# A change to a kernel

A Trainium2 kernel in Tile for eight cores. Each change is traced through the code before it is run; then its result is given, and at the end why.

## The inputs

From the reference program:

~~~python
D_MODEL = 2048
BATCH = 1
SEQ = 512
DEPTH = 1
EPS = 1e-6
D_MIX = 2 * D_MODEL
CONV_K = 4
CHUNK = 128
SSD_WIDTH = D_MIX // 2
SSD_HEAD_DIM = 64
SSD_HEADS = SSD_WIDTH // SSD_HEAD_DIM
SSD_GROUPS = 8
SSD_STATE = 128
SSD_XBC = SSD_WIDTH + 2 * SSD_GROUPS * SSD_STATE
LRU_WIDTH = D_MIX // 4
LRU_BLOCKS = 16
LRU_BLOCK = LRU_WIDTH // LRU_BLOCKS
LRU_C = 8.0
MLSTM_WIDTH = D_MIX // 4
MLSTM_HEADS = 4
MLSTM_HEAD_DIM = MLSTM_WIDTH // MLSTM_HEADS
MLSTM_QKV_BLOCK = 4
MLSTM_NBLK = MLSTM_WIDTH // MLSTM_QKV_BLOCK
MLSTM_KSCALE = MLSTM_HEAD_DIM ** -0.5
D_FF = ((8 * D_MODEL + 3 * 256 - 1) // (3 * 256)) * 256
IN_SIZES = (SSD_WIDTH, SSD_XBC, SSD_HEADS, LRU_WIDTH, LRU_WIDTH, MLSTM_WIDTH, MLSTM_WIDTH)
D_IN = sum(IN_SIZES)
IN_SPLITS = [sum(IN_SIZES[:i + 1]) for i in range(len(IN_SIZES) - 1)]
kernel_name = "hymba_ssd_rglru_mlstm_hybrid"
_first_inputs = setup_float32
_narrow_inputs = setup_float32
~~~

The reference program's inputs, by name, type and shape, before any split over the cores:

~~~text
x: bfloat16 [1, 512, 2048]
norm1_w: bfloat16 [1, 2048]
w_in: bfloat16 [1, 2048, 10272]
ssd_conv_w: bfloat16 [1, 4, 4096]
ssd_conv_b: bfloat16 [1, 4096]
ssd_dt_bias: bfloat16 [1, 32]
ssd_a_log: bfloat16 [1, 32]
ssd_d: bfloat16 [1, 32]
ssd_norm_w: bfloat16 [1, 2048]
lru_conv_w: bfloat16 [1, 4, 1024]
lru_conv_b: bfloat16 [1, 1024]
lru_w_a: bfloat16 [1, 16, 64, 64]
lru_b_a: bfloat16 [1, 1024]
lru_w_x: bfloat16 [1, 16, 64, 64]
lru_b_x: bfloat16 [1, 1024]
lru_lambda: bfloat16 [1, 1024]
ml_conv_w: bfloat16 [1, 4, 1024]
ml_conv_b: bfloat16 [1, 1024]
ml_w_q: bfloat16 [1, 256, 4, 4]
ml_w_k: bfloat16 [1, 256, 4, 4]
ml_w_v: bfloat16 [1, 256, 4, 4]
ml_w_if: bfloat16 [1, 3072, 8]
ml_b_if: bfloat16 [1, 8]
ml_norm_w: bfloat16 [1, 1024]
w_out: bfloat16 [1, 4096, 2048]
norm2_w: bfloat16 [1, 2048]
w_gate_up: bfloat16 [1, 2048, 11264]
w_down: bfloat16 [1, 5632, 2048]
norm_f_w: bfloat16 [2048]
~~~

## The kernel

This version passes the check below. Parts that the changes do not touch are left out, as marked.

~~~python
import numpy as np
from concourse import mybir
import concourse.bass as bass
BF = mybir.dt.bfloat16
F32 = mybir.dt.float32
AF = mybir.ActivationFunctionType
ALU = mybir.AluOpType
AX = mybir.AxisListType
ALL = [list(range(8))]
C8 = ("core_a", "core_b", "hbm")
EPS = 1e-6
def input_shard_spec():
# ... lines 13 to 30 left out
def kernel(tc, ins, outs):
    nc = tc.nc
    out = outs[0]
    V, S, G, T = nc.vector, nc.scalar, nc.gpsimd, nc.tensor
    I = {k: v for k, v in ins.items()}
# ... lines 36 to 43 left out
    mix = mes.enter_context(tc.tile_pool(name="mix", bufs=1))
    def ps():
        return pp.tile([128, 512], F32, name="ps", tag="ps")
    def psb():
        return pp.tile([128, 1024], BF, name="psb", tag="ps")
    def new(shape, dt, name, tag=None):
        return pool.tile(shape, dt, name=name, tag=tag or name)
    def mnew(shape, dt, name, tag=None, bufs=None):
        return mix.tile(shape, dt, name=name, tag=tag or name, bufs=bufs)
# ... lines 53 to 59 stand in the diff
        tc.add_manual_dep(dma.ins, ins.ins.name, mybir.DependencyInfo(mybir.DependencyClass.Sync, mybir.DependencyReason.DATA), reason="pace")
    ident = new([128, 128], BF, "ident")
    G.memset(ident[:], 1.0)
    G.affine_select(out=ident[:], in_=ident[:], pattern=[[1, 128]], compare_op=ALU.is_equal, fill=0.0, base=0, channel_multiplier=-1)
    onesb = new([128, 128], BF, "onesb")
    V.memset(onesb[:], 1.0)
    onesf = new([128, 128], F32, "onesf")
    V.memset(onesf[:], 1.0)
# ... lines 68 to 70 left out
    nstg = new([16, 128], BF, "nstg")
    S.dma_start(out=nstg[:], in_=I["norm1_w"][0].rearrange("(k p) -> k p", p=128))
    xr = new([128, 4, 2048], BF, "xr", tag="R32")
    xv = x.rearrange("(c p) d -> p c d", p=128)
    nc.sync.dma_start(out=xr[:, :, 0:512], in_=xv[:, :, 0:512])
    pid = nc.sync.partition_id()
    p1 = (pid // 2) * 2 + 1 - pid % 2
    wi1 = new([128, 16, 704], BF, "wi1", tag="BIG1")
    wil = new([128, 16, 128], BF, "wil")
    wiz = new([128, 16, 256], BF, "wiz", tag="BIG2")
    wig = new([128, 16, 256], BF, "wig", tag="BIG3")
    wdtp = new([128, 16, 4], BF, "wdtp")
    def ldw(dst, src, mul, n, ks=slice(0, 16)):
        return nc.sync.dma_start(out=dst, in_=w_in[:, ks, bass.ds(pid * mul + src, n)])
    def ldx(q):
        nc.sync.dma_start(out=xr[:, :, 512 * q:512 * q + 512], in_=xv[:, :, 512 * q:512 * q + 512])
    ldx(1)
    ldw(wi1[:, 0:8, 0:128], 8224, 128, 128, slice(0, 8))
    ldx(2)
# ... lines 90 to 95 stand in the diff
    def lds(row, n, src):
        D(out=stg[row:row + n, :], in_=src)
# ... lines 98 to 108 stand in the diff
    lds(51, 1, ssb[:, bass.ds(pid * 128 + 3072, 128)])
    lds(26, 4, ssc[:, bass.ds(pid * 256, 128)])
    lds(30, 4, ssc[:, bass.ds(pid * 256 + 128, 128)])
# ... lines 112 to 118 stand in the diff
    bif = I["ml_b_if"]
# ... lines 120 to 137 stand in the diff
    bdm = mnew([128, 32, 4], BF, "bdm")
    G.memset(bdm[:], 1.0)
    G.affine_select(out=bdm[:], in_=bdm[:], pattern=[[-4, 32], [0, 4]], compare_op=ALU.is_ge, fill=0.0, base=0, channel_multiplier=1)
    G.affine_select(out=bdm[:], in_=bdm[:], pattern=[[4, 32], [0, 4]], compare_op=ALU.is_ge, fill=0.0, base=3, channel_multiplier=-1)
    upf = new([128, 128], F32, "upf")
# ... lines 143 to 148 stand in the diff
            G.dma_start(out=dcolb[64 * hh:64 * hh + 64, j:j + 1],
                        in_=I["ssd_d"][0:1, 2 * j + hh:2 * j + hh + 1].broadcast_to([64, 1]))
    lwa = mnew([128, 128], BF, "lwa")
    lwx = mnew([128, 128], BF, "lwx")
    G.memset(lwa[:], 0.0)
    G.memset(lwx[:], 0.0)
# ... lines 155 to 160 stand in the diff
    wguv = I["w_gate_up"][0].rearrange("(r j p) n -> p j r n", j=2, p=128)
    def ldg(dst, j):
        ds_ = []
        for u in range(2):
            ds_.append(D(out=dst[:, :, 640 * u:640 * u + 640], in_=wguv[:, j, :, bass.ds(pid * 704 + 5632 * u, 640)]))
        for u in range(2):
            ds_.append(D(out=dst[:, :, 1280 + 64 * u:1344 + 64 * u], in_=wguv[:, j, :, bass.ds(pid * 704 + 5632 * u + 640, 64)]))
        return ds_
# ... lines 169 to 175 stand in the diff
        G.memset(hl[:], 0.0)
        V.tensor_copy(hb_[:, 0:n], src)
        V.tensor_copy(hl[:, 0:n], hb_[:, 0:n])
        V.tensor_tensor(hl[:, 32:32 + n], src, hl[:, 0:n], ALU.subtract)
        p = ps()
        T.transpose(p[0:64, 0:128], hl[:], identf[:])
        r = pool.tile([64, 128], BF, name="rows", tag="rows", bufs=1)
        V.tensor_copy(r[:], p[0:64, 0:128])
        return r
    def rowbc(src, dgt):
        V.tensor_tensor(dgt[:].rearrange("p (c t) -> p c t", c=4), identf[:].unsqueeze(1).broadcast_to([128, 4, 128]),
                        src.unsqueeze(2).broadcast_to([128, 4, 128]), ALU.mult)
        p = ps()
        T.matmul(p[:], onesf[:], dgt[:], start=True, stop=True)
        return p
    def rowbcb(src, dgt):
        for c in range(4):
            V.tensor_scalar(dgt[:, 128 * c:128 * c + 128], ident[:], src[:, c:c + 1], None, ALU.mult)
        p = ps()
        T.matmul(p[:], onesb[:], dgt[:], start=True, stop=True)
        return p
    xT = new([128, 16, 512], BF, "xT", tag="XT")
    ssq = new([128, 4, 4], F32, "ssq")
    PE, DV, AC = mybir.EngineType.PE, mybir.EngineType.DVE, mybir.EngineType.Activation
    rs = new([128, 4], F32, "rs")
    hbf = new([128, 16], F32, "hbf")
    aneg = new([128, 4], F32, "aneg")
    sp = new([128, 8], F32, "sp")
# ... lines 204 to 210 stand in the diff
    hq = mnew([128, 2, 128], BF, "hq")
    gw = mnew([128, 2, 16], BF, "gw")
    def mmk(acc, w, ks):
        for k in ks:
            T.matmul(acc[:], w[:, k, :], xT[:, k, :], start=(k == 0), stop=(k == 15))
    def diags(name, eng):
        for i in range(4):
# ... lines 218 to 274 stand in the diff
        p = ps()
        mmk(p, w, range(16))
        return p
    def vconv(src, wc, bc):
        acc = fslot("cacc")
        V.tensor_scalar(acc[:], src[:, 4:516], cols[:, wc + 3:wc + 4], cols[:, bc:bc + 1], ALU.mult, ALU.add)
        for kk in range(3):
            V.scalar_tensor_tensor(acc[:], src[:, 1 + kk:513 + kk], cols[:, wc + kk:wc + kk + 1], acc[:], ALU.mult, ALU.add)
        return acc
    def conv(src, name):
        p = ps()
        for kk in range(4):
            T.matmul(p[:], cw[:, cwi[name] + kk, :], src[:, 1 + kk:513 + kk], start=(kk == 0), stop=(kk == 3))
        return p
    def cumsum(src, n, name):
        p = ps()
        for c in range(4):
            for c2 in range(c + 1):
                T.matmul(p[:, n * c:n * c + n], upf[:] if c2 == c else onesf[:], src[:, c2, :],
                         start=(c2 == 0), stop=(c2 == c))
        t = new([128, 4 * n], F32, name)
        V.tensor_copy(t[:], p[:, 0:4 * n])
        return t
    bank = {0: (0, 0), 1: (1, 0), 3: (1, 384), 2: (2, 0)}
    off = {0: 0, 1: 512, 3: 896, 2: 1024}
    spans = [(0, 0, 512), (1, 512, 512), (2, 1024, 256)]
    def scores(lhs, rhs, nk):
        banks = [ps(), ps(), ps()]
        for j in range(4):
            b, o = bank[j]
            w = 512 - 128 * j
            for n in range(nk):
                T.matmul(banks[b][:, o:o + w], lhs(n)[:, 128 * j:128 * j + 128], rhs(n)[:, 128 * j:512], start=(n == 0), stop=(n == nk - 1))
        return banks
    def colsum(dst, src, last):
        for c in range(4):
# ... lines 311 to 317 stand in the diff
            n = cc.remote_dma_broadcast_einops(dst, src, remote_sem=sem, repeat=PAT)
            cc.wait_inc(sem, n, acquire=[dst])
# ... lines 320 to 358 stand in the diff
            T.matmul(pg[:, 16 * c:16 * c + 16], mx[:, 4 + 128 * c:132 + 128 * c], gw[:, 1, :], start=False, stop=True)
        gmine = mnew([128, 8, 8], F32, "gmine")
# ... lines 361 to 415 stand in the diff
            V.tensor_reduce(vs[:, n:n + 1], wq4[:, 3 * n + 2, :], AX.X, ALU.add)
# ... lines 417 to 471 stand in the diff
            for i in range(2):
                c = 2 * half + i
# ... lines 474 to 500 stand in the diff
            banks = [ps(), ps(), ps()]
            e = mnew([128, 1280], BF, "E", bufs=2)
            for j in (0, 1, 3, 2):
                b, o = bank[j]
                for c in range(j, 4):
                    v = banks[b][:, o + 128 * (c - j):o + 128 * (c - j) + 128]
                    T.matmul(v, sel[:, 4 * c + h, :], csrows[:], start=True, stop=(c > j))
# ... lines 508 to 511 left out
            V.tensor_tensor(prs[h][:], e[:], sc[:], ALU.mult)
        def headB(h):
            jt, hh = h // 2, h % 2
            if hh == 0:
                py[jt] = ps()
            y = py[jt][64 * hh:64 * hh + 64]
            for j in range(4):
# ... lines 519 to 531 stand in the diff
                T.matmul(pn[m][:, 128 * j:512], vv[:, j, 128 * m:128 * m + 128], prm[:, off[j]:off[j] + 512 - 128 * j], start=(j == 0), stop=(j == 3))
        pd = ps()
        for c in range(4):
            for j in range(c + 1):
                T.matmul(pd[:, c:c + 1], prm[:, off[j] + 128 * (c - j):off[j] + 128 * (c - j) + 128], onesb[:, 0:1], start=(j == 0), stop=(j == c))
        mst = new([128, 4, 4], F32, "mst")
        V.scalar_tensor_tensor(mst[:, 0, :], pd[:, 0:4], -1.0, en[:], ALU.mult, ALU.max)
        V.tensor_tensor(mst[:, 0, :], pd[:, 0:4], mst[:, 0, :], ALU.max)
        V.scalar_tensor_tensor(mst[:, 1, :], mst[:, 0, :], EPS, mst[:, 0, :], ALU.mult, ALU.mult)
        sqm = [bslot("sqm"), bslot("sqm")]
        for m in range(2):
# ... lines 543 to 550 stand in the diff
                T.matmul(pvv[:, 4 * m + c:4 * m + c + 1], sqm[m][:, 128 * c:128 * c + 128], onesb[:, 0:1], start=True, stop=True)
# ... lines 552 to 558 stand in the diff
        S.activation(lth[:], lt[0][:], AF.Tanh, scale=sp[:, 3:4], bias=sp[:, 3:4])
        la2 = fslot("la2")
# ... lines 561 to 621 stand in the diff
                if first:
                    T.matmul(ph[j][:], ident[:], xoT[:, j, :], start=True, stop=False)
# ... lines 624 to 632 stand in the diff
                T.matmul(pv[:, 4 * j + c:4 * j + c + 1], sqs[j][:, 128 * c:128 * c + 128], onesb[:, 0:1], start=True, stop=True)
        V.tensor_scalar(mst[:, 3, :], pv[:, 0:4], 1.0 / 256, EPS, ALU.mult, ALU.add)
        V.scalar_tensor_tensor(mst[:, 3, :], pv[:, 4:8], 1.0 / 256, mst[:, 3, :], ALU.mult, ALU.add)
        rpow(mst[:, 3, :])
        pyr = rowbcb(mst[:, 3, :], bslot("dgb"))
        for j in range(2):
# ... lines 639 to 647 stand in the diff
        return ffn.tile(shape, dt, name=name, tag=name, bufs=bufs)
    hwA = new([128, 8, 512], BF, "hwA", tag="XT")
    hwB = new([128, 8, 520], BF, "hwB", tag="MX")
    hT = new([128, 2, 512], BF, "hT")
    with tc.collective(replica_groups=ALL, shared_outs=[hwA[:], hwB[:]], sems=2) as cc:
        sems = cc.sems
        def ag(dst, src, sem):
            n = cc.remote_dma_broadcast_einops(dst, src, remote_sem=sem, repeat="R p f -> S p R f")
            cc.wait_inc(sem, n, acquire=[dst])
# ... lines 657 to 659 left out
        for j in range(2):
            V.tensor_scalar(hw[j][:, 0:512], ph[j][:], cols[:, 16 + j:17 + j], None, ALU.mult)
            if j == 0:
                ag(hwA[:], hw[0][:], sems[0])
# ... lines 664 to 669 left out
        ag(hwB[:], hw[1][:], sems[1])
# ... lines 671 to 678 left out
        after(nc.sync.dma_start(out=wd[:, 5 * r:5 * r + 5, :], in_=wdv[r, 0:640, :].rearrange("(j p) n -> p j n", p=128)), stred)
    after(nc.sync.dma_start(out=wdt, in_=wdv[:, 640:704, :].rearrange("r p n -> p r n")), stred)
# ... lines 681 to 685 left out
    def ag(cc, dst, src, sem):
        n = cc.remote_dma_broadcast_einops(dst, src, remote_sem=sem, repeat="R p f -> S p R f")
        cc.wait_inc(sem, n, acquire=[dst])
# ... lines 689 to 692 left out
    with tc.collective(replica_groups=ALL, shared_outs=[a[:] for a in acts] + [actt], sems=6) as cc:
        def finish_ff(f, pgt, pup):
# ... lines 695 to 703 left out
            ag(cc, acts[f][:] if f < 5 else actt[0:64], a[0:n], cc.sems[f])
        first = [(ps(), ps()) for _ in range(3)]
# ... lines 706 to 736 left out
    with tc.collective(replica_groups=ALL, shared_outs=[fin[:]], sems=4) as cc:
        for c in range(4):
# ... lines 739 to 750 left out
            ag(cc, fin[:, c], fo[:], cc.sems[c])
# ... lines 752 to 759 left out
~~~

## The check

Each version is built for the chip and then run in the instruction-level simulator with its race detector on. The run must end, and the outputs must be finite and agree with the reference within bounds. A version can fail by a data race, a semaphore race, a deadlock, NaN or inf, wrong values, a read of memory that it has not written, or a refusal by the build. The simulator fills memory that was never written with NaN and refuses most reads of bytes that still belong to an earlier tile. Tile gives a tile its slot at its first write; tiles of one tag take their slots in the order in which the code first writes them, while other ready work may be reordered; a deadlock over slots is found when the kernel is built.

## Change 1, to the kernel above

~~~diff
--- before.py
+++ after.py
@@ -53,7 +53,7 @@
     def t512(dt, name):
         return mix.tile([128, 512], F32, name=name, tag="f", bufs=8)
     def fslot(name):
-        return mix.tile([128, 512], F32, name=name, tag="f", bufs=9)
+        return mix.tile([128, 512], F32, name=name, tag="f", bufs=8)
     def bslot(name):
         return mix.tile([128, 512], BF, name=name, tag="b", bufs=6)
     def after(dma, ins):
@@ -90,6 +90,7 @@
     ldx(3)
     ldw(wi1[:, 8:16, 0:128], 8224, 128, 128, slice(8, 16))
     ldw(wdtp[:], 6144, 4, 4)
+    stg0 = new([8, 128], BF, "stg0")
     stg = new([64, 128], BF, "stg")
     mlc, ssc, mlb, ssb = I["ml_conv_w"][0], I["ssd_conv_w"][0], I["ml_conv_b"], I["ssd_conv_b"]
     D = nc.sync.dma_start
@@ -98,11 +99,15 @@
     wq4 = mnew([128, 6, 4], BF, "wq4")
     wif = mnew([128, 3, 8], BF, "wif")
     hb = new([128, 16], BF, "hb")
-    lds(18, 4, mlc[:, bass.ds(pid * 128, 128)])
-    lds(46, 1, mlb[:, bass.ds(pid * 128, 128)])
+    S.dma_start(out=hb[:, 0:4], in_=I["ssd_dt_bias"][0:1, :].broadcast_to([128, 4]))
+    S.dma_start(out=hb[:, 4:8], in_=I["ssd_a_log"][0:1, :].broadcast_to([128, 4]))
+    S.dma_start(out=stg0[5:6, :], in_=I["lru_lambda"][:, :])
+    D(out=stg0[0:4, :], in_=mlc[:, bass.ds(pid * 128, 128)])
+    D(out=stg0[4:5, :], in_=mlb[:, bass.ds(pid * 128, 128)])
     for n, nm in enumerate(["ml_w_q", "ml_w_k", "ml_w_v"]):
         D(out=wq4[:, n, :], in_=I[nm][0].rearrange("n c d -> (n c) d")[bass.ds(pid * 128, 128), :])
     D(out=wif[:], in_=I["ml_w_if"][0].rearrange("(n c) g -> c n g", n=3)[bass.ds(pid * 128, 128)])
+    ldw(wi1[:, :, 128:256], 4096, 128, 128)
     lds(34, 4, ssc[:, bass.ds(pid * 128 + 2048, 128)])
     lds(38, 4, ssc[:, bass.ds(pid * 128 + 3072, 128)])
     lds(50, 1, ssb[:, bass.ds(pid * 128 + 2048, 128)])
@@ -112,7 +117,13 @@
     lds(48, 2, ssb[:, bass.ds(pid * 256, 256)].rearrange("o (h c) -> (o h) c", h=2))
     lds(22, 4, mlc[:, bass.ds(p1 * 128, 128)])
     lds(47, 1, mlb[:, bass.ds(p1 * 128, 128)])
-    ldw(wi1[:, :, 128:256], 4096, 128, 128)
+    lds(16, 2, I["norm2_w"][0].rearrange("(k p) -> k p", p=128))
+    lds(42, 4, I["lru_conv_w"][0])
+    lds(52, 1, I["lru_conv_b"][:, :])
+    lds(53, 1, I["lru_b_a"][:, :])
+    lds(54, 1, I["lru_b_x"][:, :])
+    lds(56, 2, I["ssd_norm_w"][0].rearrange("(k p) -> k p", p=128))
+    lds(58, 1, I["ml_norm_w"][:, :])
     ldw(wi1[:, :, 256:384], 5120, 128, 128)
     for n, nm in enumerate(["ml_w_q", "ml_w_k", "ml_w_v"]):
         D(out=wq4[:, 3 + n, :], in_=I[nm][0].rearrange("n c d -> (n c) d")[bass.ds(p1 * 128, 128), :])
@@ -120,18 +131,8 @@
     ghead = pid // 2
     D(out=hb[:, 8:9], in_=bif[0:1, bass.ds(ghead, 1)].broadcast_to([128, 1]))
     D(out=hb[:, 9:10], in_=bif[0:1, bass.ds(ghead + 4, 1)].broadcast_to([128, 1]))
-    xo = mnew([128, 4, 256], BF, "xo", tag="xd")
+    xo = new([128, 4, 256], BF, "xo", tag="hT")
     D(out=xo[:], in_=xv[:, :, bass.ds(pid * 256, 256)])
-    S.dma_start(out=hb[:, 0:4], in_=I["ssd_dt_bias"][0:1, :].broadcast_to([128, 4]))
-    S.dma_start(out=hb[:, 4:8], in_=I["ssd_a_log"][0:1, :].broadcast_to([128, 4]))
-    S.dma_start(out=stg[16:18, :], in_=I["norm2_w"][0].rearrange("(k p) -> k p", p=128))
-    S.dma_start(out=stg[42:46, :], in_=I["lru_conv_w"][0])
-    S.dma_start(out=stg[52:53, :], in_=I["lru_conv_b"][:, :])
-    S.dma_start(out=stg[53:54, :], in_=I["lru_b_a"][:, :])
-    S.dma_start(out=stg[54:55, :], in_=I["lru_b_x"][:, :])
-    S.dma_start(out=stg[55:56, :], in_=I["lru_lambda"][:, :])
-    S.dma_start(out=stg[56:58, :], in_=I["ssd_norm_w"][0].rearrange("(k p) -> k p", p=128))
-    S.dma_start(out=stg[58:59, :], in_=I["ml_norm_w"][:, :])
     mneg = new([128, 128], BF, "mneg")
     G.memset(mneg[:], 0.0)
     G.affine_select(out=mneg[:], in_=mneg[:], pattern=[[1, 128]], compare_op=ALU.is_ge, fill=-1e30, base=0, channel_multiplier=-1)
@@ -143,6 +144,12 @@
     G.affine_select(out=upf[:], in_=onesf[:], pattern=[[1, 128]], compare_op=ALU.is_ge, fill=0.0, base=0, channel_multiplier=-1)
     mexp = new([128, 4], F32, "mexp")
     G.memset(mexp[:], -0.5)
+    sel = new([64, 16, 128], BF, "sel")
+    G.memset(sel[:], 1.0)
+    evs = {}
+    for nm in ("mx", "B", "C", "xs0", "xs1", "lx"):
+        evs[nm] = mnew([128, 516], BF, "ev" + nm)
+        G.memset(evs[nm][:, 0:4], 0.0)
     dcolb = new([128, 2], BF, "dcolb")
     for j in range(2):
         for hh in range(2):
@@ -155,6 +162,8 @@
     for b in range(2):
         G.dma_start(out=lwa[64 * b:64 * b + 64, 64 * b:64 * b + 64], in_=I["lru_w_a"][0, b])
         G.dma_start(out=lwx[64 * b:64 * b + 64, 64 * b:64 * b + 64], in_=I["lru_w_x"][0, b])
+    G.affine_select(out=sel[0:32], in_=sel[0:32], pattern=[[1, 16], [0, 128]], compare_op=ALU.is_equal, fill=0.0, base=0, channel_multiplier=-1)
+    G.affine_select(out=sel[32:64], in_=sel[32:64], pattern=[[1, 16], [0, 128]], compare_op=ALU.is_equal, fill=0.0, base=0, channel_multiplier=-1)
     wfb = new([128, 256], BF, "wfb")
     G.dma_start(out=wfb[:], in_=I["norm_f_w"].rearrange("(o n) -> o n", o=1).broadcast_to([128, 256]))
     wgA = new([128, 8, 1408], BF, "wgA")
@@ -169,7 +178,6 @@
     cols = new([128, 64], F32, "cols")
     hcols = new([128, 64], F32, "hcols")
     identf = new([128, 128], F32, "identf")
-    sel = new([64, 16, 128], BF, "sel")
     def hilo(src, n):
         hl = pool.tile([128, 64], F32, name="hl", tag="hl", bufs=1)
         hb_ = pool.tile([128, 16], BF, name="hib", tag="hib", bufs=1)
@@ -204,7 +212,7 @@
     rbc = mnew([128, 512], F32, "rbc")
     cw = mnew([128, 16, 128], BF, "cw")
     cwi = {"mx": 0, "mxp": 4, "B": 8, "C": 12}
-    cwc = {"mx": 18, "mxp": 22, "B": 34, "C": 38}
+    cwc = {"mx": 60, "mxp": 22, "B": 34, "C": 38}
     wbd = mnew([128, 6, 128], BF, "wbd")
     wife = mnew([128, 3, 8, 2], BF, "wife")
     wbt = mnew([128, 6, 128], BF, "wbt")
@@ -218,57 +226,57 @@
             eng.tensor_scalar(cw[:, cwi[name] + i, :], ident[:], cols[:, cwc[name] + i:cwc[name] + i + 1], None, ALU.mult)
     def mkbd(n):
         V.tensor_tensor(wbd[:, n, :].rearrange("p (a b) -> p a b", b=4), bdm[:], wq4[:, n, :].unsqueeze(1).broadcast_to([128, 32, 4]), ALU.mult)
-    with tc.manual_schedule(engines={PE, DV, AC}):
-        V.tensor_copy(identf[:], ident[:])
-        p = psb()
-        T.transpose(p[:, 0:16], nstg[:], ident[0:16, 0:16])
-        V.tensor_copy(cols[:, 0:16], p[:, 0:16])
-        pmx = ps()
-        for q in range(4):
-            for kk in range(4):
-                k = 4 * q + kk
-                p = psb()
-                for c in range(4):
-                    T.transpose(p[:, 128 * c:128 * c + 128], xr[:, c, 128 * k:128 * k + 128], ident[:])
-                if kk % 2 == 0:
-                    V.tensor_scalar(xT[:, k, :], p[:, 0:512], cols[:, k:k + 1], None, ALU.mult)
-                else:
-                    S.activation(xT[:, k, :], p[:, 0:512], AF.Copy, scale=cols[:, k:k + 1])
-            if q >= 1:
-                mmk(pmx, wi1[:, :, 0:128], range(4 * q - 4, 4 * q))
+    POOL = mybir.EngineType.Pool
+    es2 = ExitStack()
+    es2.enter_context(tc.manual_schedule(engines={PE, DV, AC, POOL}))
+    V.tensor_copy(identf[:], ident[:])
+    p = psb()
+    T.transpose(p[:, 0:16], nstg[:], ident[0:16, 0:16])
+    V.tensor_copy(cols[:, 0:16], p[:, 0:16])
+    pmx = ps()
+    def stats(q):
+        for c in range(4):
+            junk = bslot("junk")
+            if c < 2:
+                S.activation(junk[:], xr[:, c, 512 * q:512 * q + 512], AF.Square, accum_out=ssq[:, c, q:q + 1])
+            else:
+                V.scalar_tensor_tensor(junk[:], xr[:, c, 512 * q:512 * q + 512], 1.0, xr[:, c, 512 * q:512 * q + 512],
+                                       ALU.mult, ALU.mult, accum_out=ssq[:, c, q:q + 1])
+    for q in range(4):
+        if q == 3:
+            stats(q)
+            V.tensor_reduce(rs[:], ssq[:], AX.X, ALU.add)
+            V.tensor_scalar(rs[:], rs[:], 1.0 / 2048, EPS, ALU.mult, ALU.add)
+            G.tensor_tensor(rs[:], rs[:], mexp[:], ALU.pow)
+        for kk in range(4):
+            k = 4 * q + kk
+            p = psb()
             for c in range(4):
-                junk = bslot("junk")
-                if c < 2:
-                    S.activation(junk[:], xr[:, c, 512 * q:512 * q + 512], AF.Square, accum_out=ssq[:, c, q:q + 1])
-                else:
-                    V.scalar_tensor_tensor(junk[:], xr[:, c, 512 * q:512 * q + 512], 1.0, xr[:, c, 512 * q:512 * q + 512],
-                                           ALU.mult, ALU.mult, accum_out=ssq[:, c, q:q + 1])
-            if q == 1:
-                V.memset(sel[:], 1.0)
-                G.affine_select(out=sel[0:32], in_=sel[0:32], pattern=[[1, 16], [0, 128]], compare_op=ALU.is_equal, fill=0.0, base=0, channel_multiplier=-1)
-                G.affine_select(out=sel[32:64], in_=sel[32:64], pattern=[[1, 16], [0, 128]], compare_op=ALU.is_equal, fill=0.0, base=0, channel_multiplier=-1)
-        V.tensor_reduce(rs[:], ssq[:], AX.X, ALU.add)
-        V.tensor_scalar(rs[:], rs[:], 1.0 / 2048, EPS, ALU.mult, ALU.add)
-        G.tensor_tensor(rs[:], rs[:], mexp[:], ALU.pow)
-        V.tensor_copy(hbf[:, 0:8], hb[:, 0:8])
-        S.activation(aneg[:], hbf[:, 4:8], AF.Exp)
-        pst_ = psb()
-        T.transpose(pst_[:, 0:59], stg[0:59, :], ident[0:59, 0:59])
-        V.tensor_copy(cols[:, 16:59], pst_[:, 16:59])
-        S.activation(sp[:, 0:1], cols[:, 55:56], AF.Softplus, scale=-1.0)
-        mmk(pmx, wi1[:, :, 0:128], range(12, 16))
-        p = rowbcb(rs[:], bslot("dgb"))
-        V.tensor_copy(rbc[:], p[:])
-        mx = mnew([128, 516], BF, "mx")
-        G.memset(mx[:, 0:4], 0.0)
-        mxev = V.tensor_tensor(mx[:, 4:516], pmx[:], rbc[:], ALU.mult)
-        diags("mx", V)
+                T.transpose(p[:, 128 * c:128 * c + 128], xr[:, c, 128 * k:128 * k + 128], ident[:])
+            if kk % 2 == 0:
+                V.tensor_scalar(xT[:, k, :], p[:, 0:512], cols[:, k:k + 1], None, ALU.mult)
+            else:
+                S.activation(xT[:, k, :], p[:, 0:512], AF.Copy, scale=cols[:, k:k + 1])
+        if q >= 1:
+            mmk(pmx, wi1[:, :, 0:128], range(4 * q - 4, 4 * q))
+        if q < 3:
+            stats(q)
+    p = psb()
+    T.transpose(p[:, 0:6], stg0[0:6, :], ident[0:6, 0:6])
+    V.tensor_copy(cols[:, 60:64], p[:, 0:4])
+    V.tensor_copy(cols[:, 59:60], p[:, 4:5])
+    V.tensor_copy(cols[:, 55:56], p[:, 5:6])
+    diags("mx", V)
+    mmk(pmx, wi1[:, :, 0:128], range(12, 16))
+    prb = rowbcb(rs[:], bslot("dgb"))
+    S.activation(rbc[:], prb[:], AF.Copy)
+    mx = evs["mx"]
+    V.tensor_tensor(mx[:, 4:516], pmx[:], rbc[:], ALU.mult)
     yall = new([128, 4, 8, 512], BF, "yall", tag="R32")
     mxall = new([128, 8, 516], BF, "mxall", tag="MX")
     gall = new([128, 8, 8], F32, "gall")
-    def evict(p, name, tag="ev", bufs=3):
-        t = mnew([128, 516], BF, name, tag=tag, bufs=bufs)
-        G.memset(t[:, 0:4], 0.0)
+    def evict(p, nm):
+        t = evs[nm]
         V.tensor_tensor(t[:, 4:516], p[:], rbc[:], ALU.mult)
         return t
     def proj(w):
@@ -311,7 +319,7 @@
             T.matmul(dst[:, c:c + 1], src[:, 128 * c:128 * c + 128], onesb[:, 0:1], start=True, stop=True)
     def rpow(src):
         G.tensor_tensor(src, src, mexp[:], ALU.pow)
-    with tc.manual_schedule(engines={PE}), tc.collective(replica_groups=ALL, shared_outs=[mxall[:], gall[:], yall[:]], sems=6) as cc:
+    with tc.collective(replica_groups=ALL, shared_outs=[mxall[:], gall[:], yall[:]], sems=6) as cc:
         sems = cc.sems
         PAT = "R p f -> S p R f"
         def ag(dst, src, sem):
@@ -320,39 +328,25 @@
         mc = mnew([128, 2, 512], BF, "mc")
         ag(mxall[:], mx[:], sems[0])
         pcv = conv(mx, "mx")
-        silu = S.activation(mc[:, 0, :], pcv[:], AF.Silu, bias=cols[:, 46:47])
+        silu = S.activation(mc[:, 0, :], pcv[:], AF.Silu, bias=cols[:, 59:60])
         after(ldw(wi1[:, :, 384:640], 2048, 256, 256), silu)
-        V.tensor_scalar(hcols[:, 16:59], cols[:, 16:59], 0.5, None, ALU.mult)
-        V.tensor_scalar(sp[:, 2:3], sp[:, 0:1], -4.0, None, ALU.mult)
-        V.tensor_scalar(sp[:, 3:4], sp[:, 0:1], 4.0, None, ALU.mult)
-        pdt = ps()
-        for c in range(4):
-            for k in range(16):
-                T.matmul(pdt[:, 4 * c:4 * c + 4], xT[:, k, 128 * c:128 * c + 128], wdtp[:, k, :], start=(k == 0), stop=(k == 15))
         for n in range(3):
             mkbd(n)
         for g in range(2):
             V.tensor_copy(wife[:, :, :, g].rearrange("p n (h r) -> p n h r", r=2),
                           wif[:, :, 4 * g:4 * g + 4].unsqueeze(3).broadcast_to([128, 3, 4, 2]))
-        dtt = new([128, 4, 4], F32, "dtt")
-        V.tensor_tensor(dtt[:], pdt[:, 0:16].rearrange("p (c h) -> p c h", c=4), rs[:].unsqueeze(2).broadcast_to([128, 4, 4]), ALU.mult)
-        V.tensor_tensor(dtt[:], dtt[:], hbf[:, 0:4].unsqueeze(1).broadcast_to([128, 4, 4]), ALU.add)
-        dts = new([128, 4, 4], F32, "dts")
-        S.activation(dts[:], dtt[:], AF.Softplus)
-        da = new([128, 4, 4], F32, "da")
-        V.scalar_tensor_tensor(da[:], dts[:], -1.0, aneg[:].unsqueeze(1).broadcast_to([128, 4, 4]), ALU.mult, ALU.mult)
         p = psb()
         for n in range(3):
             T.transpose(p[:, 128 * n:128 * n + 128], wbd[:, n, :], ident[:])
         V.tensor_copy(wbt[:, 0:3, :].rearrange("p a b -> p (a b)"), p[:, 0:384])
         accB = ps()
-        mmk(accB, wi1[:, :, 128:256], range(0, 4))
+        mmk(accB, wi1[:, :, 128:256], range(0, 3))
         p = ps()
         for n in range(2):
             T.matmul(p[:, 0:16], wbt[:, n, :], wife[:, n].rearrange("p a b -> p (a b)"), start=(n == 0), stop=(n == 1))
         T.matmul(p[:, 16:32], wbt[:, 2, :], wife[:, 2].rearrange("p a b -> p (a b)"), start=True, stop=True)
         V.tensor_copy(gw[:].rearrange("p a b -> p (a b)"), p[:, 0:32])
-        mmk(accB, wi1[:, :, 128:256], range(4, 8))
+        mmk(accB, wi1[:, :, 128:256], range(3, 6))
         pg = ps()
         for c in range(4):
             T.matmul(pg[:, 16 * c:16 * c + 16], mc[:, 0, 128 * c:128 * c + 128], gw[:, 0, :], start=True, stop=False)
@@ -361,55 +355,113 @@
         V.tensor_copy(gmine[:].rearrange("p s (c g) -> p c s g", g=2), pg[:, 0:64].rearrange("p (c s g) -> p c s g", c=4, g=2))
         n = cc.remote_dma_broadcast_einops(gall[:], gmine[:], remote_sem=sems[1], rearrange="R p S f -> S p R f")
         cc.wait_inc(sems[1], n, acquire=[gall[:]])
-        mmk(accB, wi1[:, :, 128:256], range(8, 16))
-        eB = evict(accB, "eB")
+        mmk(accB, wi1[:, :, 128:256], range(6, 16))
+        pst_ = psb()
+        T.transpose(pst_[:, 0:59], stg[0:59, :], ident[0:59, 0:59])
+        V.tensor_copy(cols[:, 16:55], pst_[:, 16:55])
+        V.tensor_copy(cols[:, 56:59], pst_[:, 56:59])
+        V.tensor_scalar(hcols[:, 16:59], cols[:, 16:59], 0.5, None, ALU.mult)
+        V.tensor_copy(hbf[:, 0:8], hb[:, 0:8])
+        eB = evict(accB, "B")
         diags("B", V)
-        cs = cumsum(da, 4, "cs")
-        ncs = new([128, 16], F32, "ncs")
-        V.tensor_scalar(ncs[:], cs[:], -1.0, None, ALU.mult)
+        pdt = ps()
+        for c in range(4):
+            for k in range(16):
+                T.matmul(pdt[:, 4 * c:4 * c + 4], xT[:, k, 128 * c:128 * c + 128], wdtp[:, k, :], start=(k == 0), stop=(k == 15))
+        dtt = new([128, 4, 4], F32, "dtt")
+        V.tensor_tensor(dtt[:], pdt[:, 0:16].rearrange("p (c h) -> p c h", c=4), rs[:].unsqueeze(2).broadcast_to([128, 4, 4]), ALU.mult)
+        V.tensor_tensor(dtt[:], dtt[:], hbf[:, 0:4].unsqueeze(1).broadcast_to([128, 4, 4]), ALU.add)
+        diags("C", V)
+        diags("mxp", V)
         accC = ps()
-        mmk(accC, wi1[:, :, 256:384], range(0, 8))
-        csrows = hilo(cs[:], 16)
+        mmk(accC, wi1[:, :, 256:384], range(0, 4))
         bT = mnew([128, 512], BF, "bT")
         cT = mnew([128, 512], BF, "cT")
         xsT = mnew([128, 2, 512], BF, "xsT")
         S.activation(bT[:], conv(eB, "B")[:], AF.Silu, bias=cols[:, 50:51])
-        mmk(accC, wi1[:, :, 256:384], range(8, 16))
-        eC = evict(accC, "eC")
-        diags("C", V)
-        diags("mxp", V)
-        xoT = new([128, 2, 512], BF, "xoT")
-        for j in range(2):
-            p = psb()
-            for c in range(4):
-                T.transpose(p[:, 128 * c:128 * c + 128], xo[:, c, 128 * j:128 * j + 128], ident[:])
-            V.tensor_copy(xoT[:, j, :], p[:, 0:512])
+        dts = new([128, 4, 4], F32, "dts")
+        S.activation(dts[:], dtt[:], AF.Softplus)
+        S.activation(sp[:, 0:1], cols[:, 55:56], AF.Softplus, scale=-1.0)
+        V.tensor_scalar(sp[:, 2:3], sp[:, 0:1], -4.0, None, ALU.mult)
+        V.tensor_scalar(sp[:, 3:4], sp[:, 0:1], 4.0, None, ALU.mult)
+        mmk(accC, wi1[:, :, 256:384], range(4, 16))
         V.tensor_copy(hbf[:, 8:10], hb[:, 8:10])
         mxp = mnew([128, 516], BF, "mxp")
         nc.sync.dma_start(out=mxp[:], in_=mxall[:, bass.ds(p1, 1), :].rearrange("p a f -> p (a f)"))
         gs = new([128, 4, 2], F32, "gs")
         gred = V.tensor_reduce(gs[:].rearrange("p c g -> p (c g)"), gall[:].rearrange("p r f -> p f r"), AX.X, ALU.add)
         after(ldw(wil[:], 7200, 128, 128), gred)
+        after(ldw(wig[:, :, 128:256], 9248, 128, 128), gred)
         after(ldw(wig[:, :, 0:128], 6176, 128, 128), gred)
-        after(ldw(wig[:, :, 128:256], 9248, 128, 128), gred)
         after(ldw(wiz[:], 0, 256, 256), gred)
         for d in ldg(wgA, 0):
             after(d, gred)
         V.tensor_tensor(gs[:], gs[:], hbf[:, 8:10].unsqueeze(1).broadcast_to([128, 4, 2]), ALU.add)
         lf = new([128, 4, 1], F32, "lf")
         S.activation(lf[:], gs[:, :, 1:2], AF.Softplus, scale=-1.0)
+        S.activation(aneg[:], hbf[:, 4:8], AF.Exp)
+        eC = evict(accC, "C")
         accX = ps()
-        mmk(accX, wi1[:, :, 384:512], range(0, 8))
+        mmk(accX, wi1[:, :, 384:512], range(0, 6))
         S.activation(cT[:], conv(eC, "C")[:], AF.Silu, bias=cols[:, 51:52])
-        mmk(accX, wi1[:, :, 384:512], range(8, 16))
-        ex0 = evict(accX, "exs0")
-        S.activation(xsT[:, 0, :], vconv(ex0, 26, 48)[:], AF.Silu)
+        nb = cumsum(lf, 1, "nb")
+        am = new([128, 4], F32, "am")
+        V.tensor_tensor(am[:], gs[:, :, 0], nb[:], ALU.add)
+        abk = new([128, 4], F32, "abk")
+        V.tensor_scalar(abk[:], am[:], float(-np.log(16.0)), None, ALU.add)
+        da = new([128, 4, 4], F32, "da")
+        V.scalar_tensor_tensor(da[:], dts[:], -1.0, aneg[:].unsqueeze(1).broadcast_to([128, 4, 4]), ALU.mult, ALU.mult)
         for n in range(3, 6):
             mkbd(n)
+        S.activation(mc[:, 1, :], conv(mxp, "mxp")[:], AF.Silu, bias=cols[:, 47:48])
+        mmk(accX, wi1[:, :, 384:512], range(6, 11))
+        pa = rowbc(am[:], fslot("dg"))
+        mxm = mnew([128, 512], F32, "mxm")
+        V.tensor_tensor_scan(mxm[:], pa[:], onesb[:, 0:1].broadcast_to([128, 512]), 0.0, ALU.max, ALU.bypass)
+        mmk(accX, wi1[:, :, 384:512], range(11, 16))
+        ex0 = evict(accX, "xs0")
+        vc0 = vconv(ex0, 26, 48)
+        S.activation(xsT[:, 0, :], vc0[:], AF.Silu)
+        cs = cumsum(da, 4, "cs")
+        ncs = new([128, 16], F32, "ncs")
+        V.tensor_scalar(ncs[:], cs[:], -1.0, None, ALU.mult)
         p = psb()
         for n in range(2):
             T.transpose(p[:, 128 * n:128 * n + 128], wbd[:, 3 + n, :], ident[:])
         V.tensor_copy(wbt[:, 3:5, :].rearrange("p a b -> p (a b)"), p[:, 0:256])
+        accX = ps()
+        mmk(accX, wi1[:, :, 512:640], range(0, 4))
+        p = ps()
+        for n in range(2):
+            T.matmul(p[:, 128 * n:128 * n + 128], wbt[:, 3 * n, :], wbt[:, 3 * n + 1, :], start=True, stop=True)
+        V.tensor_copy(hq[:].rearrange("p a b -> p (a b)"), p[:, 0:256])
+        csrows = hilo(cs[:], 16)
+        mmk(accX, wi1[:, :, 512:640], range(4, 16))
+        ex1 = evict(accX, "xs1")
+        wgB = new([128, 8, 1408], BF, "wgB", tag="BIG1")
+        ldg(wgB, 1)
+        vc1 = vconv(ex1, 30, 49)
+        S.activation(xsT[:, 1, :], vc1[:], AF.Silu)
+        sc = mnew([128, 1280], BF, "sc")
+        bk = scores(lambda n: bT, lambda n: cT, 1)
+        for b, o, w in spans:
+            S.activation(sc[:, o:o + w], bk[b][:, 0:w], AF.Copy)
+        pmt = ps()
+        for c in range(4):
+            T.matmul(pmt[:, c:c + 1], mxm[0:1, 128 * c:128 * c + 128], onesf[0:1, 0:1], start=True, stop=True)
+        uT = mnew([128, 2, 512], BF, "uT")
+        for n in range(2):
+            p = ps()
+            T.matmul(p[:], hq[:, n, :], mc[:, n, :], start=True, stop=True)
+            S.activation(uT[:, n, :], p[:], AF.Copy)
+        en = new([128, 4], F32, "en")
+        V.tensor_tensor(en[:], nb[:], pmt[:, 0:4], ALU.subtract)
+        V.tensor_scalar(en[:], en[:], 41.0, None, ALU.min)
+        cd = fslot("cd")
+        V.tensor_tensor(cd[:].rearrange("p (c t) -> p c t", c=4), mxm[:].rearrange("p (c t) -> p c t", c=4),
+                        mneg[:].unsqueeze(1).broadcast_to([128, 4, 128]), ALU.subtract)
+        plx = ps()
+        mmk(plx, wil, range(0, 8))
         wvc = mnew([128, 2, 256], BF, "wvc")
         vs = mnew([128, 2], F32, "vs")
         for n in range(2):
@@ -417,55 +469,6 @@
             V.tensor_scalar(vs[:, n:n + 1], vs[:, n:n + 1], -1.0 / 256, None, ALU.mult)
             V.tensor_scalar(wvc[:, n, 128 * n:128 * n + 128], wbd[:, 3 * n + 2, :], vs[:, n:n + 1], None, ALU.add)
             V.tensor_scalar(wvc[:, n, 128 - 128 * n:256 - 128 * n], onesb[:], vs[:, n:n + 1], None, ALU.mult)
-        accX = ps()
-        mmk(accX, wi1[:, :, 512:640], range(0, 8))
-        p = ps()
-        for n in range(2):
-            T.matmul(p[:, 128 * n:128 * n + 128], wbt[:, 3 * n, :], wbt[:, 3 * n + 1, :], start=True, stop=True)
-        V.tensor_copy(hq[:].rearrange("p a b -> p (a b)"), p[:, 0:256])
-        nb = cumsum(lf, 1, "nb")
-        am = new([128, 4], F32, "am")
-        V.tensor_tensor(am[:], gs[:, :, 0], nb[:], ALU.add)
-        mmk(accX, wi1[:, :, 512:640], range(8, 16))
-        ex1 = evict(accX, "exs1")
-        wgB = new([128, 8, 1408], BF, "wgB", tag="BIG1")
-        ldg(wgB, 1)
-        S.activation(mc[:, 1, :], conv(mxp, "mxp")[:], AF.Silu, bias=cols[:, 47:48])
-        S.activation(xsT[:, 1, :], vconv(ex1, 30, 49)[:], AF.Silu)
-        pa = rowbc(am[:], fslot("dg"))
-        mxm = mnew([128, 512], F32, "mxm")
-        V.tensor_tensor_scan(mxm[:], pa[:], onesb[:, 0:1].broadcast_to([128, 512]), 0.0, ALU.max, ALU.bypass)
-        abk = new([128, 4], F32, "abk")
-        V.tensor_scalar(abk[:], am[:], float(-np.log(16.0)), None, ALU.add)
-        sc = mnew([128, 1280], BF, "sc")
-        bk = scores(lambda n: bT, lambda n: cT, 1)
-        for b, o, w in spans:
-            S.activation(sc[:, o:o + w], bk[b][:, 0:w], AF.Copy)
-        plx = proj(wil)
-        lx = evict(plx, "elx")
-        lxb = bslot("lxb")
-        lc = vconv(lx, 42, 52)
-        V.tensor_copy(lxb[:], lc[:])
-        pmt = ps()
-        for c in range(4):
-            T.matmul(pmt[:, c:c + 1], mxm[0:1, 128 * c:128 * c + 128], onesf[0:1, 0:1], start=True, stop=True)
-        en = new([128, 4], F32, "en")
-        V.tensor_tensor(en[:], nb[:], pmt[:, 0:4], ALU.subtract)
-        V.tensor_scalar(en[:], en[:], 41.0, None, ALU.min)
-        S.activation(en[:], en[:], AF.Exp)
-        em = mnew([128, 1280], BF, "E", bufs=2)
-        cd = fslot("cd")
-        V.tensor_tensor(cd[:].rearrange("p (c t) -> p c t", c=4), mxm[:].rearrange("p (c t) -> p c t", c=4),
-                        mneg[:].unsqueeze(1).broadcast_to([128, 4, 128]), ALU.subtract)
-        for j in range(4):
-            S.activation(em[:, off[j]:off[j] + 128], cd[:, 128 * j:128 * j + 128], AF.Exp, scale=-1.0, bias=abk[:, j:j + 1])
-            if j < 3:
-                S.activation(em[:, off[j] + 128:off[j] + 512 - 128 * j], mxm[:, 128 * j + 128:512], AF.Exp, scale=-1.0, bias=abk[:, j:j + 1])
-        uT = mnew([128, 2, 512], BF, "uT")
-        for n in range(2):
-            p = ps()
-            T.matmul(p[:], hq[:, n, :], mc[:, n, :], start=True, stop=True)
-            S.activation(uT[:, n, :], p[:], AF.Copy)
         vv = mnew([128, 4, 256], BF, "vv")
         for half in range(2):
             p = ps()
@@ -474,27 +477,28 @@
                 T.matmul(p[:, 256 * i:256 * i + 256], mx[:, 4 + 128 * c:132 + 128 * c], wvc[:, 0, :], start=True, stop=False)
                 T.matmul(p[:, 256 * i:256 * i + 256], mxp[:, 4 + 128 * c:132 + 128 * c], wvc[:, 1, :], start=False, stop=True)
             V.tensor_copy(vv[:, 2 * half:2 * half + 2, :].rearrange("p c e -> p (c e)"), p[:])
+        S.activation(en[:], en[:], AF.Exp)
+        em = mnew([128, 1280], BF, "E", bufs=2)
+        for j in range(4):
+            S.activation(em[:, off[j]:off[j] + 128], cd[:, 128 * j:128 * j + 128], AF.Exp, scale=-1.0, bias=abk[:, j:j + 1])
+            if j < 3:
+                S.activation(em[:, off[j] + 128:off[j] + 512 - 128 * j], mxm[:, 128 * j + 128:512], AF.Exp, scale=-1.0, bias=abk[:, j:j + 1])
+        mmk(plx, wil, range(8, 16))
+        lx = evict(plx, "lx")
         p = psb()
         for c in range(4):
             for j in range(2):
                 T.transpose(p[:, 256 * c + 128 * j:256 * c + 128 * j + 128], xsT[:, j, 128 * c:128 * c + 128], ident[:])
-        xd = mnew([128, 16, 64], BF, "xd", tag="xd")
-        V.tensor_tensor(xd[:], p[:].rearrange("p (g e) -> p g e", e=64),
-                        dts[:].rearrange("p c h -> p (c h)").unsqueeze(2).broadcast_to([128, 16, 64]), ALU.mult)
-        dcol = new([128, 2], F32, "dcol")
-        V.tensor_copy(dcol[:], dcolb[:])
-        dd = mnew([128, 2, 128], BF, "dd")
-        for j in range(2):
-            V.tensor_scalar(dd[:, j, :], ident[:], dcol[:, j:j + 1], None, ALU.mult)
-        po = proj(wig[:, :, 128:256])
-        ot = fslot("zt")
-        V.tensor_tensor(ot[:], po[:], rbc[:], ALU.mult)
-        tho = mnew([128, 512], BF, "tho")
-        S.activation(tho[:], ot[:], AF.Tanh, scale=0.5)
         prm = mnew([128, 1280], BF, "P", bufs=2)
         bk = scores(lambda n: mc[:, n, :], lambda n: uT[:, n, :], 2)
         for b, o, w in spans:
             V.tensor_tensor(prm[:, o:o + w], bk[b][:, 0:w], em[:, o:o + w], ALU.mult)
+        lxb = bslot("lxb")
+        lc = vconv(lx, 42, 52)
+        V.tensor_copy(lxb[:], lc[:])
+        xd = mnew([128, 16, 64], BF, "xd2")
+        V.tensor_tensor(xd[:], p[:].rearrange("p (g e) -> p g e", e=64),
+                        dts[:].rearrange("p c h -> p (c h)").unsqueeze(2).broadcast_to([128, 16, 64]), ALU.mult)
         py = [None, None]
         prs = [None] * 4
         def headA(h):
@@ -519,13 +523,11 @@
                 T.matmul(y[:, 128 * j:512], xd[:, 4 * j + h, :], prs[h][:, off[j]:off[j] + 512 - 128 * j], start=(j == 0), stop=False)
             T.matmul(y[:, :], dd[:, jt, 64 * hh:64 * hh + 64], xsT[:, jt, :], start=False, stop=True)
         headA(0)
-        lt = []
-        for (w, b) in ((lwa, 53), (lwx, 54)):
-            p = ps()
-            T.matmul(p[:], w[:], lxb[:], start=True, stop=True)
-            t = fslot("lt%d" % b)
-            S.activation(t[:], p[:], AF.Tanh, scale=0.5, bias=hcols[:, b:b + 1])
-            lt.append(t)
+        dcol = new([128, 2], F32, "dcol")
+        V.tensor_copy(dcol[:], dcolb[:])
+        dd = mnew([128, 2, 128], BF, "dd")
+        for j in range(2):
+            V.tensor_scalar(dd[:, j, :], ident[:], dcol[:, j:j + 1], None, ALU.mult)
         pn = [ps(), ps()]
         for m in range(2):
             for j in range(4):
@@ -543,8 +545,18 @@
             S.activation(sqm[m][:], pn[m][:], AF.Square)
         nsb = mnew([128, 512], F32, "nsb")
         S.activation(nsb[:], pn[0][:], AF.Copy, scale=hcols[:, 58:59])
-        pga = proj(wig[:, :, 0:128])
+        lt = []
+        for (w, b) in ((lwa, 53), (lwx, 54)):
+            p = ps()
+            T.matmul(p[:], w[:], lxb[:], start=True, stop=True)
+            t = fslot("lt%d" % b)
+            S.activation(t[:], p[:], AF.Tanh, scale=0.5, bias=hcols[:, b:b + 1])
+            lt.append(t)
+        po = proj(wig[:, :, 128:256])
+        ot = fslot("zt")
+        V.tensor_tensor(ot[:], po[:], rbc[:], ALU.mult)
         headB(0)
+        headA(1)
         pvv = ps()
         for m in range(2):
             for c in range(4):
@@ -552,7 +564,8 @@
         V.scalar_tensor_tensor(mst[:, 2, :], pvv[:, 0:4], 1.0 / 256, mst[:, 1, :], ALU.mult, ALU.add)
         V.scalar_tensor_tensor(mst[:, 2, :], pvv[:, 4:8], 1.0 / 256, mst[:, 2, :], ALU.mult, ALU.add)
         rpow(mst[:, 2, :])
-        headA(1)
+        tho = mnew([128, 512], BF, "tho")
+        S.activation(tho[:], ot[:], AF.Tanh, scale=0.5)
         la = fslot("la")
         S.activation(la[:], lt[0][:], AF.Exp, scale=sp[:, 2:3], bias=sp[:, 2:3])
         lth = fslot("lth")
@@ -561,61 +574,66 @@
         S.activation(la2[:], la[:], AF.Square)
         V.scalar_tensor_tensor(la2[:], la2[:], 1.0, lth[:], ALU.add, ALU.mult)
         V.tensor_scalar(la2[:], la2[:], 1e-18, None, ALU.max)
-        S.activation(la2[:], la2[:], AF.Ln)
-        S.activation(la2[:], la2[:], AF.Exp, scale=0.5)
         V.scalar_tensor_tensor(lth[:], lt[1][:], 1.0, lxb[:], ALU.add, ALU.mult)
-        V.scalar_tensor_tensor(la2[:], la2[:], 0.5, lth[:], ALU.mult, ALU.mult)
-        lh = fslot("lh")
-        V.tensor_tensor_scan(lh[:], la[:], la2[:], 0.0, ALU.mult, ALU.add)
+        pga = proj(wig[:, :, 0:128])
+        pmr = rowbcb(mst[:, 2, :], bslot("dgb"))
+        t1 = fslot("t1")
+        V.scalar_tensor_tensor(t1[:], tho[:], 1.0, pmr[:], ALU.add, ALU.mult)
+        yml = bslot("yml")
+        V.tensor_tensor(yml[:], nsb[:], t1[:], ALU.mult)
+        ag(yall[:, 1], yml[:], sems[3])
         lg = fslot("lg")
         V.tensor_tensor(lg[:], pga[:], rbc[:], ALU.mult)
+        woL = new([128, 16, 256], BF, "woL", tag="BIG3")
+        wov = I["w_out"][0]
+        nc.sync.dma_start(out=woL[:], in_=wov[2048:4096, :].rearrange("(k p) n -> p k n", p=128))
         lg2 = fslot("lg2")
         V.tensor_tensor(lg2[:], lg[:], lg[:], ALU.mult)
         V.tensor_scalar(lg2[:], lg2[:], 0.044715, 1.0, ALU.mult, ALU.add)
         V.tensor_tensor(lg2[:], lg2[:], lg[:], ALU.mult)
-        S.activation(lg2[:], lg2[:], AF.Tanh, scale=0.7978845608028654)
-        V.scalar_tensor_tensor(lg2[:], lg2[:], 1.0, lg[:], ALU.add, ALU.mult)
-        ylru = bslot("ylru")
-        V.scalar_tensor_tensor(ylru[:], lh[:], 0.5, lg2[:], ALU.mult, ALU.mult)
-        ag(yall[:, 0], ylru[:], sems[2])
-        woL = new([128, 16, 256], BF, "woL", tag="BIG3")
-        wov = I["w_out"][0]
-        nc.sync.dma_start(out=woL[:], in_=wov[2048:4096, :].rearrange("(k p) n -> p k n", p=128))
         sz = mnew([128, 2, 512], BF, "sz")
+        zts = []
         def gate(j, pz):
             zt = fslot("zt")
             V.tensor_tensor(zt[:], pz[:], rbc[:], ALU.mult)
             th = fslot("th")
             S.activation(th[:], zt[:], AF.Tanh, scale=0.5)
             V.scalar_tensor_tensor(sz[:, j, :], th[:], 1.0, zt[:], ALU.add, ALU.mult)
-        pz = ps()
-        mmk(pz, wiz[:, :, 0:128], range(0, 8))
-        pmr = rowbcb(mst[:, 2, :], bslot("dgb"))
-        t1 = fslot("t1")
-        V.scalar_tensor_tensor(t1[:], tho[:], 1.0, pmr[:], ALU.add, ALU.mult)
-        yml = bslot("yml")
-        V.tensor_tensor(yml[:], nsb[:], t1[:], ALU.mult)
-        ag(yall[:, 1], yml[:], sems[3])
-        mmk(pz, wiz[:, :, 0:128], range(8, 16))
-        gate(0, pz)
         headB(1)
         headA(2)
-        pz = ps()
-        mmk(pz, wiz[:, :, 128:256], range(0, 12))
+        S.activation(lg2[:], lg2[:], AF.Tanh, scale=0.7978845608028654)
+        V.scalar_tensor_tensor(lg2[:], lg2[:], 1.0, lg[:], ALU.add, ALU.mult)
+        gate(0, proj(wiz[:, :, 0:128]))
         headB(2)
         headA(3)
-        mmk(pz, wiz[:, :, 128:256], range(12, 16))
-        gate(1, pz)
-        woS = new([128, 16, 256], BF, "woS", tag="BIG2")
-        wos = wov[0:2048, :].rearrange("(r j p) n -> p j r n", j=2, p=128)
-        for j in range(2):
-            nc.sync.dma_start(out=woS[:, 8 * j:8 * j + 8, :], in_=wos[:, j])
+        S.activation(la2[:], la2[:], AF.Ln)
+        S.activation(la2[:], la2[:], AF.Exp, scale=0.5)
+        V.scalar_tensor_tensor(la2[:], la2[:], 0.5, lth[:], ALU.mult, ALU.mult)
+        lh = fslot("lh")
+        V.tensor_tensor_scan(lh[:], la[:], la2[:], 0.0, ALU.mult, ALU.add)
+        ylru = bslot("ylru")
+        V.scalar_tensor_tensor(ylru[:], lh[:], 0.5, lg2[:], ALU.mult, ALU.mult)
+        ag(yall[:, 0], ylru[:], sems[2])
         yg = [fslot("yg0"), fslot("yg1")]
         sqs = [bslot("sqs"), bslot("sqs")]
         def ssd_out(j):
             V.scalar_tensor_tensor(yg[j][:], py[j][:], 0.5, sz[:, j, :], ALU.mult, ALU.mult)
             S.activation(sqs[j][:], yg[j][:], AF.Square)
         ssd_out(0)
+        pz1 = proj(wiz[:, :, 128:256])
+        headB(3)
+        gate(1, pz1)
+        ssd_out(1)
+        woS = new([128, 16, 256], BF, "woS", tag="BIG2")
+        wos = wov[0:2048, :].rearrange("(r j p) n -> p j r n", j=2, p=128)
+        for j in range(2):
+            nc.sync.dma_start(out=woS[:, 8 * j:8 * j + 8, :], in_=wos[:, j])
+        xoT = new([128, 2, 512], BF, "xoT")
+        for j in range(2):
+            p = psb()
+            for c in range(4):
+                T.transpose(p[:, 128 * c:128 * c + 128], xo[:, c, 128 * j:128 * j + 128], ident[:])
+            S.activation(xoT[:, j, :], p[:, 0:512], AF.Copy)
         ph = [ps(), ps()]
         def oproj(kind, first=False, last=False):
             for j in range(2):
@@ -624,9 +642,7 @@
                 for r in range(8):
                     w = (woL if kind < 2 else woS)[:, 8 * (kind % 2) + r, 128 * j:128 * j + 128]
                     T.matmul(ph[j][:], w, yall[:, kind, r, :], start=False, stop=(last and r == 7))
-        headB(3)
-        ssd_out(1)
-        oproj(0, first=True)
+        oproj(1, first=True)
         pv = ps()
         for j in range(2):
             for c in range(4):
@@ -639,9 +655,10 @@
             yssd = bslot("yssd")
             V.scalar_tensor_tensor(yssd[:], yg[j][:], cols[:, 56 + j:57 + j], pyr[:], ALU.mult, ALU.mult)
             ag(yall[:, 2 + j], yssd[:], sems[4 + j])
-        oproj(1)
+        oproj(0)
         oproj(2)
         oproj(3, last=True)
+    es2.close()
     mes.close()
     ffn = es.enter_context(tc.tile_pool(name="ffn", bufs=1, reuse_waits="tile"))
     def fnew(shape, dt, name, bufs=1):
~~~

### Trace

1. Hunks in order.
 - `fslot` goes from `bufs=9` to `bufs=8` (tag "f").
 - New `stg0` [8,128]. The ml conv rows go from stg 18:22 and 46 to stg0 0:4 and 4. `lru_lambda` goes from stg 55 to stg0 5. Several S DMAs become sync DMAs.
 - `xo` moves to `pool`, tag "hT".
 - `sel` and six `evs` tiles are prepared on Pool before the schedule.
 - `cwc["mx"]` becomes 60.
 - One `manual_schedule` over PE, DV, AC and POOL, held by `es2`, spans the prologue and the first collective.
 - The prologue takes statistics of quarter 3 first.
 - The collective body is reordered: `mmk` split points, lx, gates, LRU, and the yml gather before ylru. `xd` takes tag "xd2". `oproj(1, first=True)` precedes `oproj(0)`.

2. Columns. Do all consumers of the moved rows use the new places? The stg0 transpose fills p[:, 0:6], copied by `cols[:, 60:64], p[:, 0:4]`, `cols[:, 59:60], p[:, 4:5]` and `cols[:, 55:56], p[:, 5:6]`. `diags("mx", V)` follows and reads 60..63. The mc[:,0] Silu bias is now `cols[:, 59:60]`. The Softplus reads column 55. The later copies cover 16:55 and 56:59, so 55 and 59..63 survive. The moved values are right.

3. What remains in stg? Rows written are 16–17, 22–25, 26–33, 34–41, 42–45, 47, 48–49, 50, 51, 52, 53, 54, 56–57 and 58. Rows 18–21, 46 and 55 have no writer now, yet `T.transpose(pst_[:, 0:59], stg[0:59, :], ...)` reads them, and `V.tensor_copy(cols[:, 16:55], pst_[:, 16:55])` carries NaN into cols 18..21 and 46. `hcols[:, 16:59]` then takes half of those.
 Does it spread? A transpose places row k in column k. The printed passing code also leaves rows 0–15 unwritten in this same transpose, and its columns 16..58 came out right, so an unwritten row stays in its own column. That is evidence on propagation and on the PE read, though not on a vector read: the old copy began at 16 and never touched those columns.
 Readers of cols printed: 0–15, 16–17, 22–25 (mxp), 26–33, 34–41, 42–45, 47–52, 55–57, 59, 60–63. Readers of hcols: 53, 54, 58. None is 18–21 or 46. So NaN sits in dead columns; only a check on each vector instruction's operands would object. This stays as the main residual risk.

4. Prologue. Trip q=0: transposes of k=0..3, then stats(0). q=1: mmk over 0..3, stats(1). q=2: mmk over 4..7, stats(2). q=3: stats(3), the reduce over ssq with all 16 entries written, pow on Pool with `mexp` set earlier, transposes of k=12..15, mmk over 8..11. Then 12..15 closes pmx with stop at k=15. `rs` precedes `rowbcb`, and `rbc` is evacuated by ScalarE, which may read PSUM.

5. Split accumulations. accB: 0–2, 3–5, 6–15. accC: 0–3, 4–15. The first accX: 0–5, 6–10, 11–15. The second: 0–3, 4–15. plx: 0–7, 8–15. Each k appears once, with start at 0 and stop at 15. Interleaved groups have separate `ps()` tiles, and two live tiles never share a bank, so the Trainium skill's warning in "PSUM — Partial Sum Buffer", that a second `first_mm` clears another open group's bits, does not bite.

6. Tag "f" with 8 slots, in first-write order: dg, vc0, vc1 each die quickly; cd lives until the em loop; lc dies at lxb. Then lt53, lt54, ot make 3. ot dies at tho, la makes 3, lth 4, lt53 dies, la2 makes 4, lt54 dies, leaving 3. t1 comes and goes. lg and lg2 make 5. lg dies, leaving 4; gate 0 adds zt and th for 6, then 4. lth dies, lh makes 4, and ylru leaves none. yg0, zt, th reach 3, and yg1 follows them. Eight suffice. The lines inside headA are left out; they would need three slots at once to matter.

7. Tag "b" with 6: lxb, sqm, sqm, then dgb and yml, at most 5; later ylru, sqs, sqs, dgb, yssd, where the yml send can complete independently. "P" with 2: prm and prs[0], then prs[1] after prm's pd reads and `headB(0)`; thereafter each headA(h+1) follows headB(h). "E" with 2: em is last read at the prm multiply before headA(0). No cycle.

8. PSUM pool; its count is in a left-out line. Wide places: xd's p plus three score banks is 4; py[0], pvv and headA(1)'s three is 5; py[0], py[1] and headA(3)'s three is 5; py[0], py[1], pz1 is 3; ph, pv, pyr is 4 plus py tiles already dying. This is no wider than pn, pd, lt and py together in the old code.

9. Producers before readers. da reads aneg, whose Exp precedes it, and hbf 0:8 is copied before. `abk`, `cd`, `mxm` precede the em Exps. mc[:,1] precedes uT; hq precedes uT. mkbd(3..5) precedes the wbt 3:5 transposes and wvc's wbd[5]. dd is built before headB(0), xd before headB(0), ncs and csrows before headA(0). lxb precedes the lt matmuls. xoT precedes oproj.

10. evs. `G.memset(evs[nm][:, 0:4], 0.0)` covers the left margin and `evict` writes 4:516. Names used: "B", "C", "xs0", "xs1", "lx", and mx directly; all are keys. The Pool write is ahead of the vector and PE reads by tile dependence.

11. Slot reuse. wgB (BIG1) is first written after the last wi1 matmul in code order. woL (BIG3) follows `pga` and `po`, both wig readers. woS (BIG2) follows pz1. `hT` reuses xo's slot after the xoT transposes. No reader is stranded.

12. Collective. sems[3] is sent before sems[2]; each has one gather, and all cores share that order. Each send comes before its wait and depends on no later gather, so a Pool queue in program order cannot form a cross-core cycle. `oproj(1, first=True)` writes start=True through xoT; the remaining kinds accumulate and kind 3 stops.

13. Space: six ev tiles of 1032 bytes replace three plus mx, +2064; one f slot goes, −2048; stg0 adds 256 bytes. xo leaves "xd" and xd2 replaces it at 2048. Growth is a few hundred bytes. `ExitStack` is named; its import is in no printed line, but `es` and `mes` are used as stacks.

14. Weighing. No race, slot cycle or wrong index was found. The riskiest new access is the vector read of NaN columns 18–21 and 46, closed by `cwc = {"mx": 60, ...}` and `bias=cols[:, 59:60]`, which leave those columns unread. The likely forecast is a pass; if it fails, NaN on the way is the likeliest form.

Verdict before the run: it passes the check (chance of passing: 66 in 100).

### Result

The version produced NaN or inf.

~~~text
concourse.bass_interp.WorkerFailure: Worker process crashed during simulation: 1 (exit code 1), 2 (exit code 1), 3 (exit code 1), 4 (exit code 1), 5 (exit code 1), 6 (exit code 1), 7 (exit code 1), 8 (exit code 1)
Worker 1 raised bass_rust.NonfiniteError: psb_463 has 640 nan elements, 12.82051282051282%
(The other workers' errors are in this exception's `raised`, and on stderr.)
~~~

## Trying a fix

Step 3 found it. 640 NaN are 12.82% of 4992 elements: 39 columns of 128 partitions, the read `pst_[:, 16:55]`. Five columns times 128 gives 640: 18–21 and 46. Zeroing `stg` before its DMAs also protects the `hcols` read.

~~~diff
--- before.py
+++ after.py
@@ -93,4 +93,5 @@
     stg0 = new([8, 128], BF, "stg0")
     stg = new([64, 128], BF, "stg")
+    V.memset(stg[:], 0.0)
     mlc, ssc, mlb, ssb = I["ml_conv_w"][0], I["ssd_conv_w"][0], I["ml_conv_b"], I["ssd_conv_b"]
     D = nc.sync.dma_start
~~~

The memset defines every row that the transpose of `stg[0:59, :]` reads, so columns 16:55 are finite and the later `hcols` read is too. The row DMAs overwrite the zeros after Tile's wait. No tile or byte is added. All six rows of `stg0` that its transpose reads are written already. The risk left is a second fault that the first hid in the reordered collective, such as a slot cycle or race, which the trace did not find. Chance of passing: 79 in 100.

The patched version passed the check.

The run confirms that with `stg` zeroed the version passes, so nothing later in the reordered collective fails this check; the patched version was not run on a chip. The patch cures the uninitialised read and keeps the change. Every `lds` load into `stg` now waits for the memset. Splitting the copy around columns 18–21 and 46, and keeping the `hcols` read off them too, would be the other place (not run).

## Why change 1 failed

The rule, as this run shows it: a vector read of NaN fails the check, whether or not its result is used. It comes from the simulator's NaN fill of unwritten memory. In the passing kernel every row from 16 to 58 was written and the copy began at 16, so the vector engine never read the unwritten rows 0–15.

On a chip there is no such check: stale values would reach columns 18–21 and 46 of `cols` and, through the `hcols` line, the same columns of `hcols`, which no other printed line reads (not run). So the memset makes the read defined but changes no value that the printed code goes on to use.

The trace in hindsight. Step 3 found the rows, the copy and the five columns, then ended with "only a check on each vector instruction's operands would object" and kept it as a residual risk. Step 14 called it "closed" because the columns are unread. They are not: `V.tensor_scalar(hcols[:, 16:59], cols[:, 16:59], ...)` reads them, a second vector read of NaN that step 3 mentioned and then left out of its list of readers of `cols`. Being unread downstream was taken for safety, although the stated check fails a version for NaN or for a read of memory it has not written, and says that unwritten memory holds NaN. The contrast was in the diff: the old copy read `pst_[:, 16:59]` with every row 16–58 written; the new one reads `pst_[:, 16:55]` with five of those rows unwritten. Step 3 itself noted that the old copy never touched unwritten columns, which should have moved the forecast to NaN.

The patched version passed, which bears out the trace's finding of no race and no slot cycle, as far as the check reaches.

Step 12's "Each send comes before its wait" is also loose: `cc.wait_inc` by default executes nothing; it makes later accesses of the acquired buffers wait.

To carry over. When rows move out of a shared staging tile, list the rows still written against the exact range that each later copy reads. Under this check an unwritten row inside that range fails even if its column is never used.
